# A change to a kernel

A Trainium2 kernel in Tile. Each change is traced through the code before it is run; then its result is given, and at the end why.

## The inputs

From the reference program:

~~~python
D_MODEL = 1024
BATCH = 1
SEQ = 1024
DEPTH = 2
N_A = max(1, DEPTH // 2)
N_B = DEPTH - N_A
D_CONV = D_MODEL
CONV_K = 3
N_HEADS = 16
HEAD_DIM = D_MODEL // N_HEADS
D_ATTN = N_HEADS * HEAD_DIM
Q_BLOCK = 128
EPS = 1e-6
DEPTH_2 = 1
HEAD_DIM_2 = 64
SWA_HEADS = 8
SWA_KV_HEADS = 2
SWA_GROUP = SWA_HEADS // SWA_KV_HEADS
WINDOW = 128
DIFF_HEADS = 4
DIFF_VDIM = 2 * HEAD_DIM_2
BLOCK = 128
D_FF = 2816
CONV_WIDTH = 3
RMS_EPS = 1e-6
NEG_INF = -1e30
SWA_Q = SWA_HEADS * HEAD_DIM_2
SWA_KV = SWA_KV_HEADS * HEAD_DIM_2
DIFF_QK = DIFF_HEADS * 2 * HEAD_DIM_2
DIFF_V = DIFF_HEADS * DIFF_VDIM
IN_COLS = SWA_Q + 2 * SWA_KV + 2 * DIFF_QK + DIFF_V + 2 * D_MODEL
_drawn_inputs = setup_inputs
def setup_inputs(seed=0):
    out = dict(first_inputs(seed))
    for name, value in second_inputs(seed + 1).items():
        if name != "x":
            out[name + "_2"] = value
    return out
def setup_inputs(seed=0):
    import zlib
    import numpy as np
    out = dict(_drawn_inputs(seed))
    spreads = {}
    factors = {'a_mod_b': 3.803,
     'a_norm_g': 3.612,
     'kv_mod_b': 8.0,
     'kv_norm_g': 8.0,
     'b_mod_b': 8.0,
     'b_norm_g': 8.0,
     'final_norm_g': 2.803,
     'norm1_g_2': 8.0,
     'swa_sinks_2': 200.0,
     'diff_subln_g_2': 45.981,
     'norm2_g_2': 8.0,
     'conv_b_2': 25.121,
     'final_g_2': 22.742}
    for name, (base, spread) in spreads.items():
        noise = np.random.default_rng([zlib.crc32(name.encode()), seed]).standard_normal(out[name].shape)
        drawn = base * np.exp(spread * noise) if base else spread * noise
        out[name] = __import__('jax').numpy.asarray(drawn.astype(out[name].dtype))
    for name, factor in factors.items():
        out[name] = (out[name] * factor).astype(out[name].dtype)
    return out
~~~

## The kernel

This version passes the check below. Parts that the changes do not touch are left out, as marked.

~~~python
from contextlib import ExitStack
import concourse.bacc as bacc
import concourse.bass as bass
import concourse.tile as tile
from concourse import mybir
from concourse._compat import with_exitstack
from concourse.masks import make_identity
F32 = mybir.dt.float32
F32R = mybir.dt.float32r
BF16 = mybir.dt.bfloat16
ACTF = mybir.ActivationFunctionType
ALU = mybir.AluOpType
AX = mybir.AxisListType
D = 1024
S = 1024
HT = 512
NJ = 8
DFF = 2816
NF = DFF // 128
HF = DFF // 2
NM = NF // 2
EPS = 1e-6
NEG = -1e30
# ... lines 24 to 37 left out
N_A = 7
N_AA = 8
N_STRIP = 9
# ... lines 41 to 52 stand in the diff
N_DOWN = 13
class Sched:
    SETS = {ACTF.Silu: 1, ACTF.Sigmoid: 2, ACTF.Exp: 3, ACTF.Gelu: 4, ACTF.Sqrt: 5}
    def __init__(self):
        self.clk = {"pe": 0.0, "act": 0.0, "dve": 0.0, "pool": 0.0, "sp": 0.0, "actq": 0.0, "dma": 0.0}
        self.ready = {}
        self.banks = [[0.0] for _ in range(8)]
        self.in_bank = {}
        self.fresh = {}
        self.set = 0
        self.side = []
        self.busy = False
        self.seq = 0
        self.last = {}
# ... lines 67 to 69 left out
    def when(self, x):
        if isinstance(x, (int, float)):
            return self.t + x
        if isinstance(x, (tuple, list)):
            return max(self.when(y) for y in x)
        if callable(x):
            return max(self.t, x())
        return max(self.t, self.ready.get(x.tensor.name, 0.0) + (SLACK if self.t > COLD else SLACK0))
    def spawn(self, gen, delay=0.0):
        self.side.append([self.t + delay, gen])
# ... lines 80 to 87 left out
    def turn(self, upto=None):
        if self.busy:
            return
        while self.side:
            s = min(self.side, key=lambda s: s[0])
            if s[0] > max(self.t, upto or 0.0):
                return
            self._step(s)
    def until(self, cond):
        guard = 0
        while not cond():
            assert self.side and not self.busy, "nothing can bring it about"
            guard += 1
            assert guard < 100000, ("a side task waits forever", [s[1].gi_code.co_name for s in self.side])
# ... lines 102 to 104 left out
    def bank_time(self):
        return min((b[0] for b in self.banks if b[0] is not None), default=self.t + 0.3)
# ... lines 107 to 119 left out
    def keep(self, ap):
        self.in_bank[ap.tensor.name][0] = None
    def note(self, eng, op, out, args, extra=0.0):
# ... lines 123 to 160 left out
        if eng != "pe":
            for nme in names:
                b = self.in_bank.get(nme)
                if b is not None:
                    b[0] = max(b[0] or 0.0, start + d)
class Slots:
    def __init__(self, pool, n, tag, sch, ends):
        self.pool, self.n, self.tag, self.sch, self.ends = pool, n, tag, sch, ends
        self.made = []
        self.holds = [None] * n
    def tile(self, shape, dtype, name):
        if self.ends is None:
            t = self.pool.tile(shape, dtype, tag=self.tag, name=name)
            self.made.append((t.tensor.name, self.sch.seq))
            return t
        last = self.sch.last
        free = [i for i in range(self.n) if self.holds[i] is None or self.holds[i][1] <= self.sch.seq]
        assert free, (self.tag, self.sch.seq, [h[0] for h in self.holds])
        i = min(free, key=lambda i: last.get(self.holds[i][0], (0, 0.0))[1] if self.holds[i] else -1.0)
        t = self.pool.tile(shape, dtype, tag=f"{self.tag}_{i}", name=name, bufs=1)
        self.holds[i] = t.tensor.name, self.ends[len(self.made)]
        self.made.append((t.tensor.name, self.sch.seq))
        return t
# ... lines 184 to 191 stand in the diff
            if op == "activation":
                s = Sched.SETS.get(kw["func"])
                if s and s != self.sch.set:
                    self.sch.set = s
                    self.sch.clk["act"] += 1.28
            args = [a for k, a in kw.items() if isinstance(a, bass.AP) and k not in ("accum_out", "identity")]
            extra = 0.19 * any(isinstance(kw.get(k), bass.AP) for k in ("scale", "bias")) + 0.095 * ("accum_out" in kw)
# ... lines 199 to 204 stand in the diff
        return call
def tile_net(tc, *aps, **kw):
    nc = bacc.Bacc("TRN2", target_bir_lowering=False, num_devices=1)
    same = [nc.dram_tensor(f"arg_{i}", list(a.shape), a.dtype, kind="ExternalOutput" if a is aps[-1] else
                           "ExternalInput").ap() for i, a in enumerate(aps)]
    with tile.TileContext(nc) as first:
        plan = tile_body(first, *same)
    tile_body(tc, *aps, plan=plan, **kw)
@with_exitstack
def tile_body(
# ... lines 215 to 220 left out
    b_ada_2: bass.AP, norm1_g_2: bass.AP, w_in_2: bass.AP, swa_sinks_2: bass.AP,
    diff_lambda_2: bass.AP, diff_subln_g_2: bass.AP, w_branch_swa_2: bass.AP,
    w_branch_diff_2: bass.AP, w_out_2: bass.AP, norm2_g_2: bass.AP, w_up_2: bass.AP,
    conv_w_2: bass.AP, conv_b_2: bass.AP, w_down_2: bass.AP, final_g_2: bass.AP,
    out: bass.AP,
    plan=None,
# ... lines 227 to 235 stand in the diff
    p4 = ctx.enter_context(tc.tile_pool(name="p4", bufs=N4))
    p2 = ctx.enter_context(tc.tile_pool(name="p2", bufs=N2))
    s4 = Slots(p4, N4, "b4", sch, plan and plan[0])
    s2 = Slots(p2, N2, "s2", sch, plan and plan[1])
    tp = ctx.enter_context(tc.tile_pool(name="tp", bufs=32))
    pp = ctx.enter_context(tc.tile_pool(name="pp", bufs=1, space=bass.MemoryType.PSUM))
# ... lines 242 to 244 left out
    def nm(s):
        uid[0] += 1
        return f"{s}_{uid[0]}"
    in_use = [0]
    kept = [0]
    def free(n=1):
        in_use[0] -= n
    def room(n, hold=0):
        while in_use[0] + n > N4:
            yield 0.4
        in_use[0] += hold
    def big(shape, dt=F32, name="b", held=False):
        in_use[0] += not held
        return s4.tile([128] + shape, dt, nm(name))
    def sml(w=HT, dt=F32, name="s"):
        return s2.tile([128, w], dt, nm(name))
    def tiny(w, name="t"):
        return tp.tile([128, w], F32, tag="tn", name=nm(name))
    def bank(name="ps"):
        return sch.new_bank(lambda n: pp.tile([128, HT], F32, tag=f"bk{n}", name=nm(name)))
    def f32(ap):
        return ap.bitcast(F32)
    class Piece:
        def __init__(self, w, k0, nk, c0, nc_):
            self.w, self.k0, self.nk, self.c0, self.nc = w, k0, nk, c0, nc_
            self.raw = self.h = self.l = None
# ... lines 271 to 276 stand in the diff
        def split_h(self):
            self.th = sml(self.nk * self.nc, F32R, "wh")
            sca.copy(out=self.th, in_=self.raw)
        def split_l(self):
            lo = sml(self.nk * self.nc, F32R, "wl")
            vec.tensor_tensor(out=lo, in0=self.raw, in1=f32(self.th), op=ALU.subtract)
            self.h, self.l, self.raw = self.view(self.th), self.view(lo), None
    stream = []
# ... lines 285 to 287 left out
        for what, fn in (("load", Piece.load), ("h", Piece.split_h), ("l", Piece.split_l)):
# ... lines 289 to 310 left out
    def use(pc):
        n = done_to["use"]
        if pc.h is None or stream[n:n + 1] == [pc]:
            assert stream[n] is pc, "weights are not used in their order"
            advance(n + 1)
            done_to["use"] += 1
    def chunk(w, c0, nk=8, k0=0, width=128):
        per = HT // width
        return [Piece(w, k0 + i, min(per, nk - i), c0, width) for i in range(0, nk, per)]
    A = {}
    def split_to(key, src, sh=None):
        yield from room(1 + (kept[0] if key[0] in ("h2", "act0") else 0))
        t = big([2, HT], F32R, "act")
        hi, lo = t[:, 0, :], t[:, 1, :]
        if sh is None:
            sca.copy(out=hi, in_=src)
            if src.space == bass.MemoryType.PSUM:
                sch.keep(src)
            yield t
            vec.tensor_tensor(out=lo, in0=src, in1=f32(hi), op=ALU.subtract)
        else:
            act(out=hi, in_=src, func=ACTF.Identity, bias=sh)
            yield t
            vec.scalar_tensor_tensor(out=lo, in0=src, scalar=sh, in1=f32(hi), op0=ALU.add, op1=ALU.subtract)
        A[key] = t
    def drop(name, half=None):
        for k in [k for k in A if k[0] == name and (half is None or k[2] == half)]:
            del A[k]
            free()
    def act_of(key):
        if key not in A:
            sch.until(lambda: key in A)
        return A[key]
    def span(half):
        return half if isinstance(half, tuple) else (half, 0, HT)
    def proj(pieces, name, half, last=False):
        h, c0, w = span(half)
        c = slice(c0, c0 + w)
        sch.turn(sch.bank_time())
        ps = bank("pj")[:, 0:w]
        nk = sum(p.nk for p in pieces)
        k = 0
        for pc in pieces:
# ... lines 354 to 368 left out
        for pc in pieces:
# ... lines 370 to 379 left out
    def lagged(jobs, lag):
        for p, _ in jobs:
            stream.extend(p)
        n = len(jobs)
        def run():
            for i in range(n + lag):
                if i < n:
                    jobs[i][1](0, jobs[i][0])
                if i >= lag:
                    jobs[i - lag][1](1, jobs[i - lag][0])
        return run
# ... lines 391 to 412 left out
    def alone(jobs, half):
        for p, _ in jobs:
            stream.extend(p)
        def run():
            for p, fn in jobs:
                fn(half, p)
        return run
# ... lines 420 to 425 left out
    vec.tensor_copy(out=identb, in_=ident)
# ... lines 427 to 429 left out
    V = {}
    def load_vectors(items, tag, q):
        rows = sml(128, name="rows")
# ... lines 433 to 441 left out
        ps = bank("vt")
        ten.transpose(out=ps[:, 0:r], in_=rows[0:r, :], identity=ident[0:r, 0:r])
        t = const.tile([128, r], F32, name=f"vec{tag}")
        vec.tensor_copy(out=t, in_=ps[:, 0:r])
# ... lines 446 to 458 left out
    GS = {}
    def make_gs(name, scale, g):
        t = const.tile([128, 8], F32, name=f"gs_{name}")
        vec.scalar_tensor_tensor(out=t, in0=V[scale], scalar=1.0, in1=V[g], op0=ALU.add, op1=ALU.mult)
        GS[name] = t
    def gemv_add(acc, wt, sc, k, first=False):
# ... lines 465 to 470 left out
        ps = bank("sm")
# ... lines 472 to 479 left out
        vec.tensor_reduce(out=t, in_=ps.rearrange("p (b c) -> p b c", b=4), axis=AX.X, op=ALU.add)
# ... lines 481 to 483 left out
        ps = yield from sums(acc, True)
        j = c0 // 128
        vec.tensor_tensor(out=dst[:, j:j + 4], in0=ps, in1=bias[:, j:j + 4], op=ALU.add)
    def gemv_side(w, c_lo, c_hi, sc, dst, bias, every):
        todo = [(c0, k) for c0 in range(c_lo, c_hi, HT) for k in range(8)]
        got = {}
# ... lines 490 to 509 left out
        vec.reciprocal(out=y, in_=y)
        t = tiny(width)
        vec.tensor_tensor(out=t, in0=y, in1=y, op=ALU.mult)
        vec.tensor_tensor(out=t, in0=t, in1=v, op=ALU.mult)
        vec.tensor_scalar(out=t, in0=t, scalar1=-0.5, scalar2=1.5, op0=ALU.mult, op1=ALU.add)
        r = tiny(width)
        vec.tensor_tensor(out=r, in0=y, in1=t, op=ALU.mult)
        return r
    def mean_eps(v, sums, n):
        vec.tensor_scalar(out=v, in0=sums, scalar1=1.0 / n, scalar2=EPS, op0=ALU.mult, op1=ALU.add)
    def spread(r):
        yield r
        yield from sch.a_bank()
        ps = bank("rb")
# ... lines 524 to 526 left out
        rb = sml(name="rb")
        sca.copy(out=rb, in_=ps)
        yield rb
        return rb
    def rstd_rows(acc, n):
# ... lines 532 to 536 left out
        rb = yield from spread(r)
# ... lines 538 to 540 left out
        vec.scalar_tensor_tensor(out=t, in0=xt, scalar=gs, in1=rb, op0=ALU.mult, op1=ALU.mult)
        yield t
        yield from split_to(key, t, sh)
    def scratch(name, shape, dt=F32):
        return dp.tile(shape, dt, name=name)
    xT_d = scratch("xT_d", [8, 128, S])
    x1_d = scratch("x1_d", [8, 128, S])
    k_d = scratch("k_d", [16, 128, S], F32R)
    v_d = scratch("v_d", [128, 8, D])
# ... lines 550 to 554 left out
    qa_d = scratch("qa_d", [4, 128, 2, S], F32R)
    kd_d = scratch("kd_d", [8, 128, S], F32R)
    vd_d = scratch("vd_d", [128, 8, 512])
    qd_d = scratch("qd_d", [4, 128, 2, S], F32R)
    g_d = scratch("g_d", [2, 8, 128, S])
    x4_d = scratch("x4_d", [8, 128, S])
# ... lines 561 to 566 stand in the diff
    def hs(half):
        h, c0, w = span(half)
        return slice(h * HT + c0, h * HT + c0 + w)
    flags = set()
    halo = const.tile([128, 8, 2], F32, name="halo")
    st_a = {}
    def then(gen):
        sch.spawn(gen)
        sch.turn()
    def has(st, key):
        while key not in st:
            yield 0.2
    def job_a(j, which):
        c0 = {"b": 0, "c": D, "u": 2 * D, "z": 3 * D}[which] + j * 128
        def post(ps, half):
# ... lines 582 to 609 left out
            else:
# ... lines 611 to 616 left out
                yield from split_to(("yA", j, half), y)
        def fn(half, pieces):
            then(post(proj(pieces, "hA", half), half))
            if j == 7 and which == "b":
                drop("hA", half)
# ... lines 622 to 627 stand in the diff
            n = span(half)[2]
            if pairs:
                if j % 2 == 0:
                    st["pair", half] = big([2, HT], name="xn")
# ... lines 632 to 656 left out
        def job(j):
            def fn(half, pieces):
                h, c0, n = span(half)
                xo = sml(n, name="xo")
                syn.dma_start(out=xo, in_=x_dram[j, :, hs(half)])
                ps = proj(pieces, name, half, j == 7 and c0 + n == HT)
                then(post(j, half, ps, xo))
            return chunk(w, j * 128), fn
        return [job(j) for j in range(NJ)]
    RB = {}
    def norm_side(consume):
        def done(half, s):
            acc = s.pop("acc")
            rb = yield from rstd_rows(acc[0], D)
            yield from consume(half, rb, s["x"])
        return done
    def each(xs, gen, gap=1.25):
        for j in range(NJ):
            sch.spawn(gen(j, xs[j] if xs else None), j * gap)
    def consume_kv(half, rb, xs):
        RB[half] = rb
# ... lines 678 to 686 stand in the diff
        yield t
        yield from norm_apply(t, rb, gs, sh, key)
    def hb_side(half):
        while ("rb", half) not in flags:
# ... lines 691 to 696 left out
    def keep_q(q_dst, scale=0.125):
        def post(ps, half):
            qh, ql = sml(dt=F32R, name="qh"), sml(dt=F32R, name="ql")
            act(out=qh, in_=ps, func=ACTF.Copy, scale=scale)
            sch.keep(ps)
            yield qh
            vec.scalar_tensor_tensor(out=ql, in0=ps, scalar=scale, in1=f32(qh), op0=ALU.mult, op1=ALU.subtract)
# ... lines 704 to 721 stand in the diff
        def run(ps, half):
            yield from post(ps, half)
            if end:
                end(half)
        def fn(half, pieces):
            ps = proj(pieces, name, half)
            if last:
                drop(name, half)
            then(run(ps, half))
        return chunk(w, c0), fn
    def job_v(w, c0, name, v_dst, v0, end=None, last=False):
        def fn(half, pieces):
            for b2 in range(2):
                sch.turn(sch.bank_time())
                ps = bank("pv")
                for b in range(2):
                    proj_tok(pieces, name, half, 2 * b2 + b, ps, 256 * b)
                vt = sml(name="vt")
                sca.copy(out=vt, in_=ps)
                b0 = 4 * half + 2 * b2
                store(v_dst[:, b0:b0 + 2, v0:v0 + 256], vt.rearrange("p (b c) -> p b c", b=2))
            if last:
                drop(name, half)
            if end:
                end(half)
        return chunk(w, c0, width=256), fn
    def flag(*name):
        return lambda half: flags.add(name + (half,))
    def wait(name):
        while name not in flags:
            yield 0.5
    def load_k(k_src, h0, lo, hi):
# ... lines 754 to 758 left out
        ts = [big([D], F32R, "kd") for _ in range(2)]
# ... lines 760 to 762 left out
    def load_q(q_src, half):
        ts = [big([2, HT], F32R, "qs") for _ in range(2)]
# ... lines 765 to 770 left out
        syn.dma_start(out=t[:, 0:nb * 128].rearrange("p (b c) -> p b c", b=nb), in_=v_src[:, 0:nb, c0:c0 + 128])
# ... lines 772 to 776 left out
    def turn(src, n):
        dst = wide(n * 128, name="aT", held=True)
        for b0 in range(0, n, 4):
            b1 = min(n, b0 + 4)
            yield from sch.a_bank()
            ps = bank("tr")
            for b in range(b0, b1):
                ten.transpose(out=ps[:, (b - b0) * 128:(b - b0 + 1) * 128],
                              in_=src[:, b * 128:(b + 1) * 128], identity=ident)
            sca.copy(out=dst[:, b0 * 128:b1 * 128], in_=ps[:, 0:(b1 - b0) * 128])
        yield dst
        return dst
    def fetched(loads, keys, need, fetch, tiles, ahead=1):
        for n, key in enumerate(keys):
# ... lines 791 to 795 left out
        while key not in loads:
# ... lines 797 to 815 left out
        kv, qs = {"done": set()}, {"done": set()}
        stick_in[half] = kv, qs
        def fetch(p):
            return load_k(k_d, 2 * p, 0, nk), load_v(v_d, p * 128, nk // 128)
# ... lines 820 to 823 left out
        kv, qs = stick_in[half]
        st = {}
# ... lines 826 to 896 left out
        yield from crew(live, [(p, i, h) for p in range(8) for i in range(4 * half, 4 * half + 4) for h in range(2)],
                        work, width, lambda p, i, h: rho * 0.32 * (i + 1), lambda: flags.add(("stick", half)))
# ... lines 899 to 909 left out
        syn.dma_start(out=o, in_=o_d[p, :, hs(half)])
        if (p, half) not in zs:
# ... lines 912 to 927 left out
        vec.tensor_copy(out=s3, in_=(yield from sums(acc[1], True)))
# ... lines 929 to 931 left out
        vec.tensor_tensor(out=v3, in0=r2, in1=r2, op=ALU.mult)
        vec.tensor_tensor(out=v3, in0=v3, in1=s3, op=ALU.mult)
# ... lines 934 to 948 left out
        sca.copy(out=t, in_=ps)
# ... lines 950 to 956 left out
        vec.tensor_copy(out=vas[0][:, 4 * half:4 * half + 4, :].rearrange("p b c -> p (b c)"), in_=pt)
# ... lines 958 to 968 left out
    def swa(live, half, width, rho):
        yield from wait(("qa", half))
        yield from wait(("va", half))
        D2, SINK, NSINK = cst2["D2"], cst2["SINK"], cst2["NSINK"]
        lo = 0 if half == 0 else 384
        loads = {"done": set()}
        kks = []
        def fetch(t):
            if not kks:
                kks.extend(load_k(ka_d, 0, lo, (half + 1) * HT))
            return kks[t // 2], load_q(qa_d[t], half)
        sch.spawn(fetched(loads, range(4), lambda t: ("qa", half), fetch, 4))
        st = {}
# ... lines 982 to 1041 left out
        yield from crew(live, [(t, n) for t in range(4) for n in range(4 * half, 4 * half + 4)], work, width,
                        lambda t, n: rho * 1.7, end)
    def diff(live, half, width, rho):
# ... lines 1045 to 1048 left out
        def fetch(h):
            vts[h] = load_v(vd_d, h * 128, nk // 128)
            return load_k(kd_d, 2 * h, 0, nk), load_q(qd_d[h], half)
# ... lines 1052 to 1081 left out
        st = {}
        def work(h, i):
# ... lines 1084 to 1107 left out
            vt = vts[h]
# ... lines 1109 to 1122 left out
        def sub_norm(h, o, sq):
            yield sq
            rb = yield from rstd_rows(sq, 128)
# ... lines 1126 to 1135 left out
        yield from crew(live, [(h, i) for h in range(4) for i in range(4 * half, 4 * half + 4)], work, width,
                        lambda h, i: rho * 0.66 * (i + 1), end)
    def job_br(j):
# ... lines 1139 to 1145 left out
        def fn(half, pieces):
# ... lines 1147 to 1151 left out
            if j == 7:
                drop("oa", half)
                drop("od", half)
            then(post(pa, pd, ta, td, half))
        return chunk(w_branch_swa_2[0], j * 128, nk=4) + chunk(w_branch_diff_2[0], j * 128, nk=4), fn
    def consume_ffn(half, rb, xs):
# ... lines 1158 to 1192 stand in the diff
        for j in range(NJ):
# ... lines 1194 to 1215 stand in the diff
                               (1, g[0], ALU.add), (3, g[1], ALU.add)):
                for r in range(0, rows, step):
                    kw = {"accum_op": op, "max_dma_last_dim": width * 4} if op else {}
                    while BUSY_SUM[0] < sch.t < BUSY_SUM[1]:
# ... lines 1220 to 1226 stand in the diff
    def down_in(i, h):
        t1 = sml(name="dT1")
        syn.dma_start(out=t1, in_=dn_d[0][i])
        h01, h10, h11 = h[0, 1], h[1, 0], h[1, 1]
        yield t1, h01, h10, h11
        stt = vec.scalar_tensor_tensor
        vec.tensor_tensor(out=t1, in0=t1, in1=h01, op=ALU.subtract)
        vec.tensor_tensor(out=h01, in0=h11, in1=h01, op=ALU.subtract)
        yield 0.5
        t2 = sml(name="dT2")
        stt(out=t2, in0=h11, scalar=-1.0, in1=t1, op0=ALU.mult, op1=ALU.subtract)
        yield t2
        t4 = sml(name="dT4")
        stt(out=t4, in0=t2, scalar=-1.0, in1=h10, op0=ALU.mult, op1=ALU.subtract)
# ... lines 1241 to 1244 left out
    def up_out(f, which, half, src, minus):
        if which == "a":
# ... lines 1247 to 1252 left out
            stt = vec.scalar_tensor_tensor
# ... lines 1254 to 1258 left out
            else:
                yield from wait(("halo", f))
# ... lines 1261 to 1266 left out
        else:
# ... lines 1268 to 1275 left out
            if (f // NM, half) != (0, 1):
                kind = {(0, 0): 0, (1, 0): 1, (1, 1): 6}[f // NM, half]
                store(dn_d[kind][i], t)
                flags.add(("dn", kind, i))
            if (f // NM, half) != (0, 0):
                got = st_d.setdefault(i, {})
# ... lines 1282 to 1290 stand in the diff
            a = act_of(key)
            sch.turn(sch.when((a, pc.h, pc.l)))
            first = start and i == 0
            mm(ps, lhsT=pc.h[:, i, :], rhs=a[:, 0, :], start=first, stop=False, skip_group_check=not start)
            mm(ps, lhsT=pc.h[:, i, :], rhs=a[:, 1, :], start=False, stop=False, skip_group_check=not start)
            mm(ps, lhsT=pc.l[:, i, :], rhs=a[:, 0, :], start=False, stop=i == 3, skip_group_check=not start)
    def block(m, which, k, f):
        return Piece(w_up, 4 * k, 4, (DFF if which == "g" else 0) + f * HF + m * 128, 128)
    def summed(m, which, n):
        return Piece(sg_d[n - 1]["ag".index(which)], 0, 4, m * 128, 128)
    def h2_of(k, half):
        return [("h2", 4 * k + i, half) for i in range(4)]
    def copied(ps, name):
        t = sml(name=name)
        sca.copy(out=t, in_=ps)
        sch.keep(ps)
        return t
    def up_first(ms):
        todo = [(m, [(w, block(m, w, 0, 0), block(m, w, 1, 0)) for w in "ag"]) for m in ms]
        for _, two in todo:
            stream.extend([two[0][1], two[1][1], two[0][2], two[1][2]])
        def run():
            for m, two in todo:
                pss = []
                for w, p0, _ in two:
                    sch.turn(sch.bank_time())
                    ps = bank("pj")
                    product(ps, p0, h2_of(0, 0), True)
                    store(s1_d["ag".index(w), m], copied(ps, "s1"))
                    pss.append(ps)
                for ps, (w, _, p1) in zip(pss, two):
                    product(ps, p1, h2_of(1, 0))
                    then(up_out(m, w, 0, ps, False))
        return run
    def up_rest():
        todo = [(m, w, {2: summed(m, w, 2), 3: summed(m, w, 3), 1: summed(m, w, 1), 5: block(m, w, 1, 1),
                        4: summed(m, w, 4)}) for m in range(NM) for w in "ag"]
        for n, (_, _, p) in enumerate(todo):
# ... lines 1329 to 1333 left out
        def T(n):
            return [("T", n, i) for i in range(4)]
        def fetch(n):
            m, w, _ = todo[n]
            t = sml(name="s1l")
            syn.dma_start(out=t, in_=s1_d["ag".index(w), m])
            return t
# ... lines 1341 to 1345 left out
        def run():
            got = {n: fetch(n) for n in range(2)}
            st = {}
            def first(n):
                m, w, p = todo[n]
                sch.turn(sch.bank_time())
                b2 = bank("pj")
                product(b2, p[2], T(2), True)
                s1 = got.pop(n)
# ... lines 1355 to 1359 left out
            def middle(n):
                m, w, p = todo[n]
                b2 = st[n][0]
# ... lines 1363 to 1369 left out
            def last(n):
                m, w, p = todo[n]
                b2, u, b4 = st.pop(n)
# ... lines 1373 to 1382 left out
                middle(n)
            for k in [("T", n, i) for n in (1, 2, 3) for i in range(4)]:
                del A[k]
# ... lines 1386 to 1391 stand in the diff
    def act_side():
        todo = [(kind, i) for kind in range(7) for i in range(NM)]
        got = {}
        for n in range(len(todo) + AHEAD_ACT):
            if n < len(todo):
                yield from wait(("dn",) + todo[n])
# ... lines 1398 to 1408 left out
    def down():
        def of(s, j):
            src, k0, c0 = [(w_down, 0, 0), (w_down, NM, 0), (sw_d[1], 0, 0), (sw_d[2], 0, 0), (w_down, NM, 512),
# ... lines 1412 to 1417 left out
        stt = vec.scalar_tensor_tensor
        def multiply(ps, pieces, kind, c, start, last):
            k = 0
            for pc in pieces:
                use(pc)
                for i in range(pc.nk):
# ... lines 1424 to 1426 left out
                    for n, (w, x) in enumerate(((pc.h, 0), (pc.h, 1), (pc.l, 0))):
                        mm(ps, lhsT=w[:, i, :], rhs=a[:, x, c], start=first and n == 0, stop=k == NM - 1 and n == 2,
                           skip_group_check=not start)
# ... lines 1430 to 1433 left out
        two = {}
# ... lines 1435 to 1502 left out
        ps = f["ps"][b]
# ... lines 1504 to 1532 left out
        vec.tensor_reduce(out=v, in_=f["ss"][:, 3 * bs[0]:3 * bs[0] + 3 * nb].rearrange("p (b g) -> p b g", g=3),
                          axis=AX.X, op=ALU.add)
# ... lines 1535 to 1544 left out
                    vec.scalar_tensor_tensor(out=y[:, c], in0=f["ps"][b], scalar=r[:, n:n + 1], in1=fin["g"][:, c],
                                             op0=ALU.mult, op1=ALU.mult)
# ... lines 1547 to 1550 left out
    def end_v(half):
        flags.add(("v", half))
    def jobs_q(last=False):
        return [job(b_w_qz[0], p * 128, "hb", keep_q(q_d[p]), flag("q", p), last and p == 7) for p in range(8)]
    def jobs_z(last=True):
        return [job_z(p, last and p == 7) for p in range(8)]
    def again(jobs):
        return [([Piece(p.w, p.k0, p.nk, p.c0, p.nc) for p in ps], fn) for ps, fn in jobs]
    ja = [job_a(j, w) for j in range(NJ) for w in ("u", "c", "z", "b")]
# ... lines 1560 to 1569 stand in the diff
        js += [job(w_in, C_QA + t * 128, "h1", keep_q(qa_d[t], 0.125 / slope(2 * t)), flag("qa") if t == 3 else None) for t in range(4)]
        js += [job_v(w_in, C_VD + g * 256, "h1", vd_d, g * 256) for g in range(2)]
        for h in range(4):
            js.append(job(w_in, C_KD + h * 128, "h1", keep_k(kd_d, 2 * h)))
            js.append(job(w_in, C_QD + h * 128, "h1", keep_q(qd_d[h], 0.125 / slope(2 * h + 1)), flag("qd", h)))
# ... lines 1575 to 1590 left out
    c1 = jobs_c1()
# ... lines 1592 to 1600 left out
    with tc.manual_schedule():
        def load_x(half):
            ts = [big([D], name="xk") for _ in range(4)]
# ... lines 1604 to 1607 left out
        def x_side(xk, half):
# ... lines 1609 to 1614 left out
            ts = []
# ... lines 1616 to 1790 left out
        sch.spawn(weight_sums())
        for run in run_a:
            run()
        sch.until(lambda: "mods_1" in flags)
        run_ao0()
        flags.add("rest")
# ... lines 1797 to 1806 stand in the diff
        run_q1()
        run_z1a()
        sch.until(lambda: ("stick", 0) in flags)
        sch.spawn(ob_load(0))
        sch.until(lambda: "mods_2" in flags)
# ... lines 1812 to 1825 left out
        sch.spawn(h2_side())
        run_g1()
        run_up0()
        sch.until(lambda: ("attn2", 1) in flags)
        run_br1()
# ... lines 1831 to 1837 stand in the diff
        run_last()
        sch.until(lambda: not sch.side)
    return s4.plan(), s2.plan()
_INS = ['x', 'c', 'a_mod_w', 'a_mod_b', 'a_norm_g', 'a_w_in', 'a_conv_w', 'a_w_out', 'kv_mod_w', 'kv_mod_b',
        'kv_norm_g', 'w_kv', 'b_mod_w', 'b_mod_b', 'b_norm_g', 'b_w_qz', 'b_w_out', 'final_norm_g', 'c_2',
# ... lines 1843 to 1846 left out
def kernel(**inputs):
# ... lines 1848 to 1854 left out
    for name in _INS:
        a = _np.ascontiguousarray(inputs[name])
        arrays[f"in_{name}_dram"] = a
        args.append(nc.dram_tensor(f"in_{name}_dram", a.shape, _mybir.dt.from_np(a.dtype), kind="ExternalInput").ap())
    for i, (shape, dtype) in enumerate(_OUTS):
        dt = _mybir.dt.from_np(_np.dtype(dtype))
        args.append(nc.dram_tensor(f"out_{i}_dram", shape, dt, kind="ExternalOutput").ap())
# ... lines 1862 to 1865 left out
~~~

## The check

Each version is built for the chip and then run in the instruction-level simulator with its race detector on. The run must end, and the outputs must be finite and agree with the reference within bounds. A version can fail by a data race, a semaphore race, a deadlock, NaN or inf, wrong values, a read of memory that it has not written, or a refusal by the build. The simulator fills memory that was never written with NaN and refuses most reads of bytes that still belong to an earlier tile. Tile gives a tile its slot at its first write; tiles of one tag take their slots in the order in which the code first writes them, while other ready work may be reordered; a deadlock over slots is found when the kernel is built. The race detector takes semaphore waits and drains, with what follows from them, as order. Queue order serves between TensorE's matmuls and transposes, except in the row-tile case below; on another engine it does not order a compute instruction's write after an earlier compute instruction's read, whatever the distance. It also counts as data races, when nothing orders them, two engines on one PSUM bank and 32-partition quadrant, reads included; two matmuls from different row tiles of one tiling mode into one bank and quadrant; and two Pool instructions in which different Q7 cores both read or both write the same 16 partitions, the cores being counted from each operand's start partition. A wait on an engine's compute instruction covers its earlier compute instructions. Most reads of SBUF or PSUM bytes last written under another tensor's name are refused, padding included.

## Change 1, to the kernel above

~~~diff
--- before.py
+++ after.py
@@ -41,12 +41,12 @@
 N_SP = 8
 T_XT = 55.0
 EVERY = 1.8
-N_K = 7
 N_Z = 2
 N_G = 7
 M_BR = 4
 M_WO = 5
 T_SUM = 130.0
+E_SUM0 = 4.8
 E_SUM = 6.0
 BUSY_SUM = (600.0, 880.0)
 AHEAD_ACT = 5
@@ -184,8 +184,8 @@
     def plan(self):
         return [self.sch.last.get(name, (seq, 0.0))[0] for name, seq in self.made]
 class Engine:
-    def __init__(self, eng, name, sch):
-        self.eng, self.name, self.sch = eng, name, sch
+    def __init__(self, eng, name, sch, dry):
+        self.eng, self.name, self.sch, self.dry = eng, name, sch, dry
     def __getattr__(self, op):
         f = getattr(self.eng, op)
         def call(out, *value, **kw):
@@ -199,6 +199,8 @@
             self.sch.note(self.name, op, out, args, extra)
             if "accum_out" in kw:
                 self.sch.ready[kw["accum_out"].tensor.name] = self.sch.ready[out.tensor.name]
+            if self.dry:
+                return None
             if op in ("matmul", "memset"):
                 return f(out, *value, **kw)
             return f(out=out, **kw)
@@ -227,9 +229,9 @@
 ):
     nc = tc.nc
     sch = Sched()
-    ten, sca, vec, syn, pol = (Engine(e, n, sch) for e, n in (
+    ten, sca, vec, syn, pol = (Engine(e, n, sch, plan is None) for e, n in (
         (nc.tensor, "pe"), (nc.scalar, "act"), (nc.vector, "dve"), (nc.sync, "sp"), (nc.gpsimd, "pool")))
-    acq = Engine(nc.scalar, "actq", sch)
+    acq = Engine(nc.scalar, "actq", sch, plan is None)
     mm = ten.matmul
     act = sca.activation
     const = ctx.enter_context(tc.tile_pool(name="const", bufs=1))
@@ -271,6 +273,8 @@
         def view(self, t):
             return t[:, 0:self.nk * self.nc].rearrange("p (k c) -> p k c", k=self.nk)
         def load(self):
+            assert self.w.space != bass.MemoryType.DRAM or self.w.tensor.name.startswith(("in_", "arg_")) or (
+                self.w.tensor.name in summed_up), "used before it is summed up"
             self.raw = sml(self.nk * self.nc, name="wr")
             src = self.w[self.k0 * 128:(self.k0 + self.nk) * 128, self.c0:self.c0 + self.nc]
             syn.dma_start(out=self.view(self.raw), in_=src.rearrange("(k p) c -> p k c", p=128))
@@ -561,6 +565,8 @@
     dn_d = [scratch(f"dn_d{i}", [NM, 128, HT]) for i in range(7)]
     s1_d = scratch("s1_d", [2, NM, 128, HT])
     sg_d = [[scratch(f"sg_d{i}{w}", [512, HF]) for w in "ag"] for i in range(4)]
+    sk_d = [scratch(f"sk_d{i}", [512, D]) for i in range(4)]
+    s0_d = scratch("s0_d", [8, 128, HT])
     sw_d = [scratch(f"sw_d{i}", [HF, 512]) for i in range(4)]
     def store(dst, src):
         pol.dma_start(out=dst, in_=src)
@@ -622,6 +628,9 @@
         fn.name = "hA"
         fn.post = lambda ps, half: then(post(ps, half))
         return chunk(a_w_in[0], c0), fn
+    def hold(src):
+        if src.space == bass.MemoryType.PSUM:
+            sch.keep(src)
     def res_jobs(w, name, gate, x_dram, out_dram, done=None, extra_g=None, pairs=False):
         st = {}
         def post(j, half, ps, xo):
@@ -678,9 +687,56 @@
         def one(j, x):
             yield from norm_apply(x, rb, GS["kv"][:, j:j + 1], V["kv_sh"][:, j:j + 1], ("hkv", j, half))
             free(j % 2)
-        each(xs, one)
+        if half == 0:
+            each(xs, one)
+        else:
+            combine("hkv", "Tk", rb, xs, GS["kv"], V["kv_sh"], 4.0, 4)
         flags.add(("rb", half))
         yield 0.0
+    def combine(name, T, rb, xs, gs, sh, gap, tiles=0):
+        stt = vec.scalar_tensor_tensor
+        h, t1, t2 = {}, {}, {}
+        def early(i):
+            for k in (i, 4 + i):
+                stt(out=xs[k], in0=xs[k], scalar=gs[:, k:k + 1], in1=rb, op0=ALU.mult, op1=ALU.mult)
+                yield xs[k]
+                act(out=xs[k], in_=xs[k], func=ACTF.Identity, bias=sh[:, k:k + 1])
+            a0 = act_of((name, i, 0))
+            yield xs[i], xs[4 + i]
+            yield from room(1)
+            two = big([2, HT], name="T12")
+            t1[i], t2[i] = two[:, 0, :], two[:, 1, :]
+            vec.tensor_tensor(out=t1[i], in0=f32(a0[:, 0, :]), in1=xs[i], op=ALU.subtract)
+            vec.tensor_tensor(out=t1[i], in0=t1[i], in1=f32(a0[:, 1, :]), op=ALU.add)
+            stt(out=t2[i], in0=xs[4 + i], scalar=-1.0, in1=t1[i], op0=ALU.mult, op1=ALU.subtract)
+            yield t2[i]
+            yield from split_to((T, 2, i), t2[i])
+            flags.add((T, "early", i))
+        def late():
+            for i in range(4):
+                yield from wait((T, "early", i))
+            for i in range(4):
+                vec.tensor_tensor(out=xs[i], in0=xs[4 + i], in1=xs[i], op=ALU.subtract)
+                yield 0.7
+                sch.spawn(split_to((T, 3, i), xs[i]))
+                yield 0.7
+            for i in range(4):
+                sch.spawn(split_to((T, 1, i), t1[i]))
+                yield 0.9
+            for i in range(4):
+                a1 = act_of((name, 4 + i, 0))
+                stt(out=t2[i], in0=t2[i], scalar=-1.0, in1=f32(a1[:, 0, :]), op0=ALU.mult, op1=ALU.subtract)
+                vec.tensor_tensor(out=t2[i], in0=t2[i], in1=f32(a1[:, 1, :]), op=ALU.subtract)
+                yield t2[i]
+                sch.spawn(split_to((T, 4, i), t2[i]))
+                yield 0.7
+            drop(name, 0)
+            for i in range(4):
+                yield from split_to((name, 4 + i, 1), xs[4 + i])
+            free(4 + tiles)
+        for i in range(4):
+            sch.spawn(early(i), i * gap)
+        sch.spawn(late())
     def from_dram(x_dram, half, j, rb, gs, sh, key):
         t = sml(name="xb")
         syn.dma_start(out=t, in_=x_dram[j, :, hs(half)])
@@ -704,18 +760,25 @@
             store(f32(q_dst[:, 0, hs(half)]), f32(qh))
             store(f32(q_dst[:, 1, hs(half)]), f32(ql))
         return post
-    def keep_k(k_dst, h0):
+    def keep_k(k_dst, h0, minus=False):
         def post(ps, half):
             ts = [sml(dt=F32R, name="ks") for _ in range(2)]
             for h in range(2):
                 hi = slice(64 * h, 64 * h + 64)
-                sca.copy(out=ts[h][hi], in_=ps[hi])
-            sch.keep(ps)
+                if minus:
+                    act(out=ts[h][hi], in_=ps[hi], func=ACTF.Copy, scale=-1.0)
+                else:
+                    sca.copy(out=ts[h][hi], in_=ps[hi])
+            hold(ps)
             yield ts
             for h in range(2):
                 hi = slice(64 * h, 64 * h + 64)
                 lo = slice(64 - 64 * h, 128 - 64 * h)
-                vec.tensor_tensor(out=ts[h][lo], in0=ps[hi], in1=f32(ts[h][hi]), op=ALU.subtract)
+                if minus:
+                    vec.scalar_tensor_tensor(out=ts[h][lo], in0=ps[hi], scalar=-1.0, in1=f32(ts[h][hi]), op0=ALU.mult,
+                                             op1=ALU.subtract)
+                else:
+                    vec.tensor_tensor(out=ts[h][lo], in0=ps[hi], in1=f32(ts[h][hi]), op=ALU.subtract)
                 store(f32(k_dst[h0 + h, :, hs(half)]), f32(ts[h]))
         return post
     def job(w, c0, name, post, end=None, last=False):
@@ -1158,35 +1221,8 @@
         yield 0.0
         if half == 0:
             RB["f"] = rb
-            return
-        for i in range(4):
-            sch.spawn(combined(i, rb, xs[i], xs[4 + i]), i * 6.0)
-    def combined(i, rb, x0, x1):
-        stt = vec.scalar_tensor_tensor
-        h = []
-        for k, x in ((i, x0), (4 + i, x1)):
-            stt(out=x, in0=x, scalar=GS["2"][:, k:k + 1], in1=rb, op0=ALU.mult, op1=ALU.mult)
-            yield x
-            act(out=x, in_=x, func=ACTF.Identity, bias=V["sh2"][:, k:k + 1])
-            h.append(x)
-        a0, a1 = act_of(("h2", i, 0)), act_of(("h2", 4 + i, 0))
-        yield h
-        t1, t2 = sml(name="T1"), sml(name="T2")
-        vec.tensor_tensor(out=t1, in0=f32(a0[:, 0, :]), in1=h[0], op=ALU.subtract)
-        vec.tensor_tensor(out=t1, in0=t1, in1=f32(a0[:, 1, :]), op=ALU.add)
-        stt(out=t2, in0=h[1], scalar=-1.0, in1=t1, op0=ALU.mult, op1=ALU.subtract)
-        yield t2
-        yield from split_to(("T", 2, i), t2)
-        vec.tensor_tensor(out=h[0], in0=h[1], in1=h[0], op=ALU.subtract)
-        yield h[0]
-        yield from split_to(("T", 3, i), h[0])
-        yield from split_to(("T", 1, i), t1)
-        stt(out=t2, in0=t2, scalar=-1.0, in1=f32(a1[:, 0, :]), op0=ALU.mult, op1=ALU.subtract)
-        vec.tensor_tensor(out=t2, in0=t2, in1=f32(a1[:, 1, :]), op=ALU.subtract)
-        yield t2
-        yield from split_to(("T", 4, i), t2)
-        yield from split_to(("h2", 4 + i, 1), h[1])
-        flags.add(("T", i))
+        else:
+            combine("h2", "T", rb, xs, GS["2"], V["sh2"], 6.0)
     def h2_side():
         while "f" not in RB:
             yield 1.0
@@ -1194,22 +1230,22 @@
             sch.spawn(from_dram(x4_d, 0, j, RB["f"], GS["2"][:, j:j + 1], V["sh2"][:, j:j + 1], ("h2", j, 0)))
             yield 3.0
         del RB["f"]
-    def h2_end():
-        for i in range(4):
-            yield from wait(("T", i))
-        drop("h2", 0)
     w_up = w_up_2[0]
     w_down = w_down_2[0]
+    summed_up = set()
     def weight_sums():
         def up(n):
             return lambda k, f: w_up[512 * k:512 * k + 512, n * DFF + f * HF:n * DFF + (f + 1) * HF]
         def down(k, f):
             return w_down[HF * k:HF * k + HF, 512 * f:512 * f + 512]
+        def kv(k, f):
+            return w_kv[512 * k:512 * k + 512].rearrange("r (n f c) -> r f n c", n=2, f=2)[:, f]
+        skv = [t.rearrange("r (n c) -> r n c", n=2) for t in sk_d]
         paced = const.tile([128, 1], F32, name="paced")
         while sch.t < T_SUM:
             yield 2.0
-        for W, g in [(up(n), [sg_d[i][n] for i in range(4)]) for n in range(2)] + [(down, sw_d)]:
-            rows, width = g[0].shape
+        for W, g in [(kv, skv)] + [(up(n), [sg_d[i][n] for i in range(4)]) for n in range(2)] + [(down, sw_d)]:
+            rows, width = g[0].shape[0], g[0].shape[-1]
             step = rows // 8
             for to, of, op in ((0, W(0, 1), None), (2, W(0, 0), None), (0, W(1, 1), ALU.add),
                                (2, W(0, 1), ALU.add), (1, W(0, 0), None), (3, W(1, 0), None),
@@ -1220,7 +1256,8 @@
                         yield 2.0
                     pol.tensor_copy(out=paced, in_=f32(stream[done_to["l"] - 1].l[:, 0, 0:1]))
                     pol.dma_start(out=g[to][r:r + step], in_=of[r:r + step], **kw)
-                    yield E_SUM
+                    yield E_SUM if g is not skv else E_SUM0
+            summed_up.update(t.tensor.name for t in g)
     fhalo = const.tile([128, NF, 2], F32, name="fhalo")
     st_f = {}
     st_d = {}
@@ -1282,9 +1319,6 @@
                 got[f // NM, half] = t
                 if len(got) == 3:
                     sch.spawn(down_in(i, st_d.pop(i)))
-    def hold(src):
-        if src.space == bass.MemoryType.PSUM:
-            sch.keep(src)
     def product(ps, pc, keys, start=False):
         use(pc)
         for i, key in enumerate(keys):
@@ -1386,6 +1420,141 @@
                 free()
             last(len(todo) - 1)
             for k in [("T", 4, i) for i in range(4)] + h2_of(1, 1):
+                del A[k]
+                free()
+        return run
+    def unit_k(j):
+        def o00(bs):
+            then(keep_k(k_d, 2 * j)(bs[0], 0))
+        def o10(bs):
+            then(keep_k(k_d, 8 + 2 * j, True)(bs[0], 0))
+        def o11(bs, v):
+            t = sml(name="y11")
+            vec.tensor_tensor(out=t, in0=bs[0], in1=v[0], op=ALU.add)
+            sch.keep(bs[0])
+            then(keep_k(k_d, 8 + 2 * j, True)(t, 1))
+        def o01(bs, u):
+            vec.tensor_tensor(out=bs[0], in0=bs[0], in1=u[0], op=ALU.add)
+            sch.keep(bs[0])
+            then(keep_k(k_d, 2 * j)(bs[0], 1))
+        def w(k, f):
+            return [Piece(w_kv, 4 * k, 4, 512 * f + j * 128, 128)]
+        p = {0: w(0, 0), 6: w(1, 0), 5: w(1, 1)}
+        p.update({n: [Piece(sk_d[n - 1], 0, 4, j * 128, 128)] for n in range(1, 5)})
+        return dict(p=p, tok=False, s1=[s0_d[j]], o00=o00, o10=o10, o11=o11, o01=o01)
+    def unit_v(g):
+        def put(half, b2, c0, fill):
+            t = sml(name="vt")
+            fill(t)
+            b0 = 4 * half + 2 * b2
+            store(v_d[:, b0:b0 + 2, c0:c0 + 256], t.rearrange("p (b c) -> p b c", b=2))
+        c0, c1 = g * 256, 512 + g * 256
+        def o00(bs):
+            for b2 in range(2):
+                put(0, b2, c0, lambda t: sca.copy(out=t, in_=bs[b2]))
+        def o10(bs):
+            for b2 in range(2):
+                put(0, b2, c1, lambda t: act(out=t, in_=bs[b2], func=ACTF.Copy, scale=-1.0))
+            if g == 1:
+                end_v(0)
+        def o11(bs, v):
+            for b2 in range(2):
+                put(1, b2, c1, lambda t: vec.scalar_tensor_tensor(out=t, in0=bs[b2], scalar=-1.0, in1=v[b2],
+                                                                  op0=ALU.mult, op1=ALU.subtract))
+                sch.keep(bs[b2])
+        def o01(bs, u):
+            for b2 in range(2):
+                put(1, b2, c0, lambda t: vec.tensor_tensor(out=t, in0=bs[b2], in1=u[b2], op=ALU.add))
+            if g == 1:
+                end_v(1)
+        def w(src, k0, c):
+            return [Piece(src, k0 + k, 2, c, 256) for k in (0, 2)]
+        p = {0: w(w_kv, 0, D + c0), 6: w(w_kv, 4, D + c0), 5: w(w_kv, 4, D + c1)}
+        p.update({n: w(sk_d[n - 1], 0, 512 + c0) for n in range(1, 5)})
+        return dict(p=p, tok=True, s1=[s0_d[4 + 2 * g + b] for b in range(2)], o00=o00, o10=o10, o11=o11, o01=o01)
+    def times(un, bs, n, keys, start=False):
+        if not un["tok"]:
+            product(bs[0], un["p"][n][0], keys, start)
+            return
+        for q in range(4):
+            o = bs[q // 2][:, 256 * (q % 2):256 * (q % 2) + 256]
+            for i, key in enumerate(keys):
+                pc = un["p"][n][i // 2]
+                use(pc)
+                a = act_of(key)
+                sch.turn(sch.when((a, pc.h, pc.l)))
+                c = slice(128 * q, 128 * q + 128)
+                for m, (x, wt) in enumerate(((0, pc.h), (0, pc.l), (1, pc.h))):
+                    mm(o, lhsT=a[:, x, c], rhs=wt[:, i % 2, :], start=start and q % 2 == 0 and i == 0 and m == 0,
+                       stop=i == 3 and m == 2, skip_group_check=True)
+    def banks_of(un):
+        bs = []
+        for _ in un["s1"]:
+            sch.turn(sch.bank_time())
+            bs.append(bank("pj"))
+        return bs
+    def firsts(units, name):
+        for a in range(0, len(units), 2):
+            for n in (0, 6):
+                for un in units[a:a + 2]:
+                    stream.extend(un["p"][n])
+        def run():
+            for a in range(0, len(units), 2):
+                two = [(un, banks_of(un)) for un in units[a:a + 2]]
+                for un, bs in two:
+                    times(un, bs, 0, [(name, i, 0) for i in range(4)], True)
+                    for b, d in zip(bs, un["s1"]):
+                        store(d, copied(b, "s1"))
+                for un, bs in two:
+                    times(un, bs, 6, [(name, 4 + i, 0) for i in range(4)])
+                    un["o00"](bs)
+        return run
+    def others(units, name, T, order):
+        steps = {"f": (2,), "m": (3, 1), "l": (5, 4)}
+        for what, k in order:
+            for n in steps[what]:
+                stream.extend(units[k]["p"][n])
+        st = {}
+        fs = [k for what, k in order if what == "f"]
+        got = {}
+        def fetch(k):
+            got[k] = []
+            for d in units[k]["s1"]:
+                t = sml(name="s1l")
+                syn.dma_start(out=t, in_=d)
+                got[k].append(t)
+        def keys(n):
+            return [(T, n, i) for i in range(4)]
+        def run():
+            for k in fs[:2]:
+                fetch(k)
+            for what, k in order:
+                un = units[k]
+                if what == "f":
+                    bs = banks_of(un)
+                    times(un, bs, 2, keys(2), True)
+                    for b, t in zip(bs, got.pop(k)):
+                        vec.tensor_tensor(out=b, in0=b, in1=t, op=ALU.add)
+                        sch.keep(b)
+                    st[k] = bs, [copied(b, "u") for b in bs]
+                    nxt = fs[fs.index(k) + 2:fs.index(k) + 3]
+                    for k2 in nxt:
+                        fetch(k2)
+                elif what == "m":
+                    bs, u = st[k]
+                    times(un, bs, 3, keys(3))
+                    v = [copied(b, "v") for b in bs]
+                    ds = banks_of(un)
+                    times(un, ds, 1, keys(1), True)
+                    un["o11"](ds, v)
+                    st[k] = bs, u, ds
+                else:
+                    bs, u, ds = st.pop(k)
+                    times(un, bs, 5, keys(4))
+                    un["o10"](bs)
+                    times(un, ds, 4, [(name, 4 + i, 1) for i in range(4)])
+                    un["o01"](ds, u)
+            for k in [(T, n, i) for n in range(1, 5) for i in range(4)] + [(name, 4 + i, 1) for i in range(4)]:
                 del A[k]
                 free()
         return run
@@ -1560,10 +1729,11 @@
     run_a = [staged(ja[:N_A], 0), alone(ja[N_A:N_AA], 0), alone(again(ja[:N_AA]), 1), lagged(ja[N_AA:], 2)]
     ao = res_jobs(a_w_out[0], "yA", "a_gt", xT_d, x1_d, norm_side(consume_kv), pairs=True)
     run_ao0, run_ao1 = alone(ao, 0), alone(again(ao), 1)
-    ks = [job(w_kv, p * 128, "hkv", keep_k(k_d, 2 * p)) for p in range(8)]
-    run_k = [alone(ks[:N_K], 0), alone(again(ks[:N_K]), 1), lagged(ks[N_K:], 0)]
-    run_v = lagged([job_v(w_kv, D + g * 256, "hkv", v_d, g * 256,
-                          end_v if g == 3 else None, g == 3) for g in range(4)], 0)
+    kv = [unit_k(j) for j in range(4)] + [unit_v(g) for g in range(2)]
+    run_kv0 = firsts(kv, "hkv")
+    run_kv1 = others(kv, "hkv", "Tk", [("f", 0), ("f", 1), ("f", 2), ("f", 3), ("m", 0), ("l", 0), ("m", 1), ("l", 1),
+                                       ("m", 2), ("l", 2), ("f", 4), ("m", 3), ("l", 3), ("f", 5), ("m", 4), ("l", 4),
+                                       ("m", 5), ("l", 5)])
     bo = res_jobs(b_w_out[0], "oB", "b_gt", x1_d, None, done_b, extra_g="fin_g")
     def jobs_c1():
         js = [job(w_in, C_KA, "h1", keep_k(ka_d, 0)), job(w_in, C_VA, "h1", post_va)]
@@ -1797,10 +1967,9 @@
         run_ao1()
         sch.spawn(hb_side(0), 30.0)
         sch.spawn(hb_side(1), 80.0)
-        for run in run_k:
-            run()
+        run_kv0()
+        run_kv1()
         flags.discard("rest")
-        run_v()
         sch.spawn(attention_1())
         run_q0()
         run_z0()
@@ -1831,7 +2000,6 @@
         run_up0b()
         run_wo1()
         run_up0c()
-        sch.spawn(h2_end())
         sch.spawn(act_side())
         run_up1()
         ahead.update(load=AHEAD_LOAD + E_L, h=AHEAD_H + E_H, l=AHEAD_L + E_H)
~~~

### Trace

1. The hunks, in order.
- Constants: `N_K` goes and `E_SUM0 = 4.8` comes.
- `Engine` takes `dry`, set from `plan is None`. In that mode it notes the timing and emits nothing.
- `Piece.load` gains an assertion on `summed_up`.
- New DRAM scratch: `sk_d`, 4 of [512,1024], and `s0_d` [8,128,512].
- `hold` moves up.
- `consume_kv` half 1 calls `combine`, which makes `T12` tiles and splits `Tk`.
- `keep_k` gets `minus` and uses `hold`.
- `combined` and `h2_end` go; `combine` serves `h2` too.
- `weight_sums` adds the kv group.
- New `unit_k`, `unit_v`, `times`, `banks_of`, `firsts`, `others` use PSUM "pj" banks.
- The K and V jobs are replaced by `run_kv0` and `run_kv1`.

2. Dry mode. Could the plan change meaning if nothing is emitted? `plan()` reads only `sch.last` and `made`, and both are filled before `if self.dry: return None`. In the planning pass `tile()` with `ends is None` makes tiles that `Engine` calls no longer write, so those written only through `Engine` ask for no slot. The second call has `plan=plan`, and everything is emitted there. Whether an omitted line uses a returned instruction is left out.

3. `summed_up` is assigned further down than `Piece.load`. It is a local of `tile_body` read through a closure, and loads start with the stream inside `manual_schedule`, after `summed_up = set()`. The views in `skv` keep `.tensor`, so the names added match `self.w.tensor.name` of `sk_d`. The inputs are called `in_...` or `arg_...`. The name test closes.

4. When are the kv sums ready? There are 8 operations over 8 row steps, 64 DMAs. 64 × 4.8 = 307 after `T_SUM = 130`, about 437 in model time. The assertion stops the build if a piece is loaded earlier. The start time of `run_kv1` rests on omitted lines, so this stays open, but only as a build refusal. If it is met, Tile orders DRAM reads after the writes.

5. Sum shapes. `kv(k,f)` gives [512,2,512], with n selecting K or V columns and f the half. `skv` is [512,2,512], rows = 512, step = 64, and width is `shape[-1]` = 512. Source and destination agree. The accumulating DMAs run on Pool, where the Trainium skill ("DMA: Bandwidth & Descriptors") puts accumulation; it also wants a wait between an accumulate and another access of the same bytes. Each pair names the same DRAM tile, whose accesses Tile tracks. Row step r of `g[1] += g[0]` follows the earlier writes of both.

6. The algebra. Activations are A00 = `(name,i,0)`, A01 = `(name,4+i,0)`, A10 = `xs[i]`, A11 = `xs[4+i]`. From `early`, T1 = A00−A10 and T2 = −A11−T1 = A10−A11−A00. From `late`, T3 = A11−A10 and T4 = −T2−A01 = A00+A11−A10−A01. Weight sums are g0 = B01+B11, g1 = B00+g0, g2 = B00+B01, g3 = B10+g1.

7. The products.
- `firsts`: A00·B00 is saved to `s1`; adding A01·B10 gives C00.
- "f": U = A00B00 + T2·g1.
- "m": V = U + T3·g2 = −A00B01−A00B11+A10B11−A11B11, and Dn = T1·g0. V+Dn = −(A10B01+A11B11), negated by `minus` for heads 8+2j, half 1: right.
- "l": V + T4·B11 = −(A00B01+A01B11), negated for half 0: right. Dn + A11·g3 + U = A10B00+A11B10, for heads 2j, half 1: right.

`p[n]` takes `sk_d[n-1]`, which matches each.

8. Is a source overwritten too early? T3 overwrites `xs[i]` only after all four "early" flags, when T1 and T2 exist. `t2[i]` is rewritten after split (T,2,i) has been emitted, since the flag follows `yield from split_to`. Split (T,3,i) reads `xs[i]`, which nothing later writes. `xs[4+i]` keeps A11 for its final split. Closed.

9. Accumulating after a Vector write. In "f", `vec.tensor_tensor(out=b, in0=b, in1=t)` writes PSUM, and later matmuls use start False. The Trainium skill's "PSUM — Partial Sum Buffer" says Vector writes neither set nor clear `has_written`. The T2 product set the bits across the bank, so T3 adds onto U. No other group opens in that bank, because `sch.keep(b)` and `copied` keep it out of the list.

10. V's two regions per bank. `start` holds for q=0,i=0,m=0 and q=2,i=0,m=0. q=0 clears bank 0 and writes columns 0–255. q=1 finds clear bits at 256–511 and overwrites. q=2 starts in bank 1. For n=6, 3, 5 and 4 start is False and all bits are set. The group at columns 0–255 is complete before q=1 begins. Closed.

11. Banks held through `run_kv1`. f0–f3 hold 4; m0 5, l0 3; m1 4, l1 2; m2 3, l2 1; f4 3; m3 4, l3 2; f5 4; m4 6, l4 2; m5 4, l5 0. The peak is 6 of 8, leaving two for side tasks. Each end is read by a non-PE engine, which gives the bank a free time. In `firsts` two V units use 4.

12. `keep_k` on SBUF. `o11` passes `t`, so `hold` skips `keep`. The inputs `ps[hi]` and `ts[h][hi]` start on the same partition, 0 or 64, so no two-quadrant SBUF pair arises. For `minus`, `(-ps) - hi` is the right low part. The PSUM readers, Scalar then Vector, touch the same tile and Tile serializes them.

13. Scratch indices. K uses `s0_d[0..3]`, V uses `4+2g+b` = 4..7. All are stored in `firsts` before `fetch` reads them. V stores cover b0 = 0, 2, 4, 6 and columns g·256 and 512+g·256, so all of `v_d`. K covers heads 0–7 and 8–15 in both halves. The V end flags come in `l` of unit 5, after unit 4. Pending K posts get five V steps before `attention_1` is spawned.

14. Stream order. `firsts` extends n=0 for both units, then n=6 for both, and the run uses them that way. For V, q=1..3 call `use` again on a used piece; `h` is set and `stream[n]` is another piece, so it passes. `others` extends 2 / 3,1 / 5,4 in the order used.

15. `drop(name, 0)` is now inside `late`. Could it precede the last half-0 matmul's `act_of`? For hkv, `firsts` is about 42–50 µs of matmuls, while `late` needs rstd, 12 for the gaps, then about 15, near 35. By these figures there is no margin. `h2_end` used to be spawned after `run_up0c`, and nothing printed replaces that wait. If it were early, `act_of` would find no side task that makes the key and the build would stop. Room waits and omitted lines set the real times. Since only model bookkeeping is dropped and slots come from the last planned use, no memory fault follows.

16. The big-tile count. hkv half 0 is 8, xs pairs 4, T12 4, T2 4, making 20. T3, T1 and T4 splits are spawned, so they may wait in `room` while `late` reaches the drop. `free(4 + tiles)` = 8 returns 4 T12 and 4 pair tiles for hkv; h2 frees 4. The counts balance. `N4` and `hb_side`'s demand are left out.

17. Weighing. Algebra, bits, indices, banks and ordering close. What remains is build-time scheduling (steps 4, 15, 16), possible but not shown. The riskiest new access is the matmul onto Vector-written U, closed by the T2 product's set bits and `sch.keep(b)`. The forecast is a pass.

Verdict before the run: it passes the check (chance of passing: 75 in 100).

### Result

The version passed the check. It also gave the right result on a Trainium2 chip.

## Why change 1 passed

A near version deadlocked:

~~~text
DeadlockException: Deadlock detected!
Tile wr_60_321 (needed by I-322, InstDMACopy from kernel.py::204) is waiting for a slot of tag 's2' of pool 'p2' (bufs=16); all of that tag's slots are held by acc_48_276, nt_52_293, nt_53_295, rb_44_261, rows_58_308, wh_54_297, wl_57_306, wr_15_170, wr_17_175, wr_19_180, wr_21_185, wr_33_220, wr_36_233, wr_42_254, wr_46_268, wr_50_282.
If the tiles on a line above must be live at the same time, raise bufs= for their tag or give some of them another tag.
  line 2023, in kernel: tile_net(tc, *args)
  line 210, in tile_net: with tile.TileContext(nc) as first:
~~~

From that version to this one (the hunks that bear on the fault; 6 others are left out):

~~~diff
--- before.py
+++ after.py
@@ -168,8 +169,7 @@
         self.made = []
         self.holds = [None] * n
-    def tile(self, shape, dtype, name, long=False):
+    def tile(self, shape, dtype, name):
         if self.ends is None:
-            n = self.n // 2
-            t = self.pool.tile(shape, dtype, tag=self.tag + "l" * long, name=name, bufs=n if long else self.n - n)
+            t = self.pool.tile(shape, dtype, tag=self.tag, name=name)
             self.made.append((t.tensor.name, self.sch.seq))
             return t
@@ -185,6 +185,6 @@
         return [self.sch.last.get(name, (seq, 0.0))[0] for name, seq in self.made]
 class Engine:
-    def __init__(self, eng, name, sch):
-        self.eng, self.name, self.sch = eng, name, sch
+    def __init__(self, eng, name, sch, dry):
+        self.eng, self.name, self.sch, self.dry = eng, name, sch, dry
     def __getattr__(self, op):
         f = getattr(self.eng, op)
@@ -200,4 +200,6 @@
             if "accum_out" in kw:
                 self.sch.ready[kw["accum_out"].tensor.name] = self.sch.ready[out.tensor.name]
+            if self.dry:
+                return None
             if op in ("matmul", "memset"):
                 return f(out, *value, **kw)
@@ -228,7 +230,7 @@
     nc = tc.nc
     sch = Sched()
-    ten, sca, vec, syn, pol = (Engine(e, n, sch) for e, n in (
+    ten, sca, vec, syn, pol = (Engine(e, n, sch, plan is None) for e, n in (
         (nc.tensor, "pe"), (nc.scalar, "act"), (nc.vector, "dve"), (nc.sync, "sp"), (nc.gpsimd, "pool")))
-    acq = Engine(nc.scalar, "actq", sch)
+    acq = Engine(nc.scalar, "actq", sch, plan is None)
     mm = ten.matmul
     act = sca.activation
@@ -257,6 +259,6 @@
         in_use[0] += not held
         return s4.tile([128] + shape, dt, nm(name))
-    def sml(w=HT, dt=F32, name="s", long=False):
-        return s2.tile([128, w], dt, nm(name), long)
+    def sml(w=HT, dt=F32, name="s"):
+        return s2.tile([128, w], dt, nm(name))
     def tiny(w, name="t"):
         return tp.tile([128, w], F32, tag="tn", name=nm(name))
@@ -700,5 +704,7 @@
             a0 = act_of((name, i, 0))
             yield xs[i], xs[4 + i]
-            t1[i], t2[i] = sml(name="T1", long=True), sml(name="T2", long=True)
+            yield from room(1)
+            two = big([2, HT], name="T12")
+            t1[i], t2[i] = two[:, 0, :], two[:, 1, :]
             vec.tensor_tensor(out=t1[i], in0=f32(a0[:, 0, :]), in1=xs[i], op=ALU.subtract)
             vec.tensor_tensor(out=t1[i], in0=t1[i], in1=f32(a0[:, 1, :]), op=ALU.add)
@@ -1328,5 +1336,5 @@
         return [("h2", 4 * k + i, half) for i in range(4)]
     def copied(ps, name):
-        t = sml(name=name, long=True)
+        t = sml(name=name)
         sca.copy(out=t, in_=ps)
         sch.keep(ps)
@@ -1478,6 +1486,6 @@
                 c = slice(128 * q, 128 * q + 128)
                 for m, (x, wt) in enumerate(((0, pc.h), (0, pc.l), (1, pc.h))):
-                    mm(o, lhsT=a[:, x, c], rhs=wt[:, i % 2, :], start=start and i == 0 and m == 0,
-                       stop=i == 3 and m == 2, skip_group_check=not start)
+                    mm(o, lhsT=a[:, x, c], rhs=wt[:, i % 2, :], start=start and q % 2 == 0 and i == 0 and m == 0,
+                       stop=i == 3 and m == 2, skip_group_check=True)
     def banks_of(un):
         bs = []
@@ -1513,5 +1521,5 @@
             got[k] = []
             for d in units[k]["s1"]:
-                t = sml(name="s1l", long=True)
+                t = sml(name="s1l")
                 syn.dma_start(out=t, in_=d)
                 got[k].append(t)
~~~

The easiest place to break was the planning pass. In the near version `Slots.tile`, with `ends` None, divided the pool between two tags by `bufs=n if long else self.n - n`, and every planning instruction was emitted. The message places the deadlock in that pass, at `with tile.TileContext(nc) as first`. `wr_60_321` wants one of 16 slots of `s2`, and the 16 names listed hold them all. None is a `T1`, `T2`, `s1`, `u` or `v`, so the slots set aside as `long` could not help.

Here `if self.dry: return None`, with `plan is None` passed as `dry`, emits nothing through `Engine` while planning. Tile gives a slot at the first write, so a `tile()` call without one takes none. `sch.note` still runs before that return, so `plan()` has its ends. The second pass gives each slot its own tag, `f"{self.tag}_{i}"` with `bufs=1`, and asserts that one is free. The kernel before the change did emit while planning, but with the whole pool under one tag.

The deciding rule, a slot at first write, is the check's; the message shows the shortage. The two changes, one tag for the whole pool and no emission while planning, were not run separately, so whether the first alone would have sufficed is not shown.

The trace in hindsight. Step 2 decided it: tiles that no engine call writes "ask for no slot". The recounts hold: 8 × 8 = 64 DMAs, 64 × 4.8 = 307.2, a peak of 6 banks at `("m", 4)`, the fifth "m", and 8 + 4 + 4 + 4 = 20 big tiles. Steps 2, 4, 15 and 16 rested on left-out lines, and the "near 35" of step 15 was an estimate. The pass settles them for this build: no sum was loaded too early, no key was dropped too early and `room` sufficed. Step 10 also closes a second hazard: the near version's `start=start and i == 0 and m == 0` would let q=1 clear the bits of q=0 in its bank, by the Trainium skill's PSUM page. That was not run.

To carry over. When a kernel is traced once to plan its slots and once to be built, check whether the planning pass emits writes, since each first write needs a slot there too, and check the slot count per tag in that pass.
